# A change to a kernel

A Trainium2 kernel in raw Bass. Each change is traced through the code before it is run; then its result is given, and at the end why.

## The inputs

From the reference program:

~~~python
D_MODEL = 1024
BATCH = 1
SEQ = 256
DEPTH = 2
EPS = 1e-6
MLA_HEADS = 8
MLA_Q_LORA = 256
MLA_KV_LORA = 128
MLA_NOPE = 128
MLA_ROPE = 64
MLA_V = 128
MLA_QK = MLA_NOPE + MLA_ROPE
MLA_IN = MLA_Q_LORA + MLA_KV_LORA + MLA_ROPE
ROPE_THETA = 10000.0
Q_BLOCK = 128
MLSTM_HEADS = 8
MLSTM_V = D_MODEL // MLSTM_HEADS
MLSTM_QK = MLSTM_V // 2
MLSTM_QK_TOT = MLSTM_HEADS * MLSTM_QK
MLSTM_V_TOT = MLSTM_HEADS * MLSTM_V
MLSTM_IN = 2 * MLSTM_QK_TOT + MLSTM_V_TOT + D_MODEL + 2 * MLSTM_HEADS
MLSTM_CHUNK = 64
CONV_W = 4
GATE_CAP = 15.0
D_FF = 7 * D_MODEL // 2
N_EXPERTS = 8
TOP_K = 2
N_EVEN = (DEPTH + 1) // 2
N_ODD = DEPTH // 2
GRID_W = 64
HEAD_DIM = 64
ATT_Q_HEADS = 8
ATT_KV_HEADS = 2
ATT_Q_W = ATT_Q_HEADS * HEAD_DIM
ATT_KV_W = ATT_KV_HEADS * HEAD_DIM
HY_WIDTH = 512
HY_ORDER = 2
HY_BANDS = 16
HY_EMB = 1 + 2 * HY_BANDS
HY_FFN = 64
HY_FAST_DECAY = 0.3
HY_SLOW_DECAY = 1.5
HY_TARGET = 1e-2
GLA_HEADS = 4
GLA_DK = 64
GLA_DV = 128
GLA_RANK = 16
GLA_NORMALIZER = 16.0
def setup_inputs(seed=0):
    out = dict(first_inputs(seed))
    for name, value in second_inputs(seed + 1).items():
        if name != "x":
            out[name + "_2"] = value
    return out
def setup_inputs(seed=0):
    import zlib
    import numpy as np
    out = dict(_drawn_inputs(seed))
    spreads = {}
    factors = {'ln_mix_2': 2.943,
     'attn_qnorm_2': 8.0,
     'attn_knorm_2': 8.0,
     'hy_b1_2': 4.5,
     'hy_b2_2': 3.09,
     'hy_b3_2': 2.774,
     'hy_freq_2': 7.449,
     'gla_b_lr_2': 2.712,
     'gla_onorm_2': 6.929,
     'ln_x_2': 8.0,
     'ln_mem_2': 8.0,
     'x_qnorm_2': 8.0,
     'x_knorm_2': 8.0,
     'ln_mlp_2': 3.54}
    for name, (base, spread) in spreads.items():
        noise = np.random.default_rng([zlib.crc32(name.encode()), seed]).standard_normal(out[name].shape)
        drawn = base * np.exp(spread * noise) if base else spread * noise
        out[name] = jnp.asarray(drawn.astype(out[name].dtype))
    for name, factor in factors.items():
        out[name] = (out[name] * factor).astype(out[name].dtype)
    return out
~~~

## The kernel

This version passes the check below. Parts that the changes do not touch are left out, as marked.

~~~python
import math
from contextlib import ExitStack, contextmanager
import numpy as np
import concourse.bass as bass
from concourse import mybir
F32 = mybir.dt.float32
BF16 = mybir.dt.bfloat16
F32R = mybir.dt.float32r
I32 = mybir.dt.int32
U32 = mybir.dt.uint32
ALU = mybir.AluOpType
ACT = mybir.ActivationFunctionType
AX = mybir.AxisListType
P = 128
T = 256
TT = T // P
D = 1024
KD = D // P
EPS = 1e-6
# ... lines 20 to 22 left out
CAP = P
NE = 8
NJOB = NE + 4
UNIT = 256
NEG = -1e30
def constants():
    c = {}
    eye = np.eye(P, dtype=np.float32)
# ... lines 31 to 42 left out
    c["rot16"] = rotation(16)
    for g in range(2):
        e = np.zeros((P, P), np.float32)
        e[64 * g + i % 64, i] = 1.0
# ... lines 47 to 53 stand in the diff
    sel = np.zeros((NJOB, NJOB, P), np.float32)
    sel[np.arange(NJOB), np.arange(NJOB), :] = 1.0
    c["row_select"] = sel.reshape(NJOB, -1)
    c["earlier"] = (i[:, None] < i[None, :]).astype(np.float32)
# ... lines 58 to 75 left out
    cs = np.stack([np.cos(a), np.sin(a)])
# ... lines 77 to 83 left out
        self.kt, self.cols = ap.shape[1], ap.shape[2]
        self.loads = loads or [(lambda t: t, ap)]
class Stream:
# ... lines 87 to 108 left out
    def weights(self, w, cols, parts=1):
        for c in range(0, w.shape[1], cols):
            self.add(Slab(w[:, c:min(c + cols, w.shape[1])].rearrange("(k p) n -> p k n", p=P), parts))
def program(nc, A, out):
# ... lines 113 to 119 left out
        def vector(self, f):
            f(nc.vector)
# ... lines 122 to 126 left out
    def stage(*names):
# ... lines 128 to 137 left out
    def sb(c, name, shape, dt=F32):
        return c.enter_context(nc.sbuf_tensor(f"{name}_{nc.next_id()}", shape, dt))
    class Steps:
        def __init__(self, engine, sem):
            self.engine, self.sem, self.n = engine, sem, 0
        def did(self, inst):
            self.n += 1
            inst.then_inc(self.sem, 1)
            return self.n
        def settle(self, n=None):
            self.engine.wait_ge(self.sem, self.n if n is None else n)
    with ctx:
        ctx.enter_context(nc.allow_non_contiguous_dma(reason="small vectors"))
        ps = ctx.enter_context(nc.psum_tensor("ps", [P, 8, 512], F32))
# ... lines 152 to 157 left out
        w_hi = sb(ctx, "w_hi", [P, NHI, 2048], F32R)
        xh = sb(ctx, "x_hi", [P, KD, T], F32R)
        xl = sb(ctx, "x_lo", [P, KD, T], F32R)
# ... lines 161 to 167 stand in the diff
        zeros = sb(ctx, "zeros", [P, 512], BF16)
        junk = sb(ctx, "junk", [P, 8])
        eye = K["eye"]
        landed = [nc.alloc_semaphore(name=f"slab_landed{s}", num=100 + s) for s in range(NSLOT)]
        w_hi_done, w_lo_done, w_used, x_in, eye_in, early_in, rows_in, late_in, memory_in, spectra_in, spectra_out, cleared, routed_in = (
# ... lines 173 to 175 left out
        def bank(b):
            return ps[:, b, :]
        def flat(x):
            return x.rearrange("p a n -> p (a n)")
        def wide(x, n):
            return x.unsqueeze(1).broadcast_to([P, n, x.shape[1]])
        stream = Stream()
        cursor = {"next": 0, "hi": 0, "lo": 0}
        def rows(w):
# ... lines 185 to 198 left out
        for s in range(2):
# ... lines 200 to 204 left out
                return lambda t: t[:, k, 512:768].rearrange("p (h n) -> p h n", h=4)
            stream.add(Slab(w, 3, loads=[(nope_part(k), heads[:, k, :, 0:128]) for k in range(2)] + [(rope_part(k), heads[:, k, :, 128:192]) for k in range(2)]))
# ... lines 207 to 213 stand in the diff
        spectra_dram = [[nc.dram_tensor(f"spectra_{l}_{o}", (P, 2048), F32).ap() for o in range(2)] for l in range(2)]
        stream.start_section()
# ... lines 216 to 284 left out
        def linear(srcs, items, extra=(), pool=None, hooks={}, side_banks=0):
# ... lines 286 to 292 left out
            NB = 8 - side_banks - (1 if normed and side_banks == 0 else 0)
# ... lines 294 to 435 left out
            def f(engine, b, more):
                src = b[:, 0:dst.shape[1] * dst.shape[2]].rearrange("p (a n) -> p a n", a=dst.shape[1])
                return nc.vector.tensor_copy(dst, src)
            return f
        def scale_to(dst, rs):
            def f(engine, b, more):
                m = dst.shape[1]
                return nc.vector.tensor_tensor(dst, b[:, 0:m * T].rearrange("p (a n) -> p a n", a=m), wide(rs[:, :], m), ALU.mult)
            return f
        def scale_rows_to(dst, rcol):
            def f(engine, b, more):
                w = dst.shape[2]
                return nc.vector.tensor_tensor(dst, b[:, 0:TT * w].rearrange("p (t n) -> p t n", t=TT), rcol[:, :].unsqueeze(2).broadcast_to([P, TT, w]), ALU.mult)
            return f
        def add_to(dst):
            def f(engine, b, more):
                return nc.vector.tensor_tensor(dst, dst, b.rearrange("p (a n) -> p a n", a=dst.shape[1]), ALU.add)
            return f
        def fm(cols, out_, engine="dve"):
            return ("fm", cols, None, engine, out_)
        def tm(lo, width, out_, engine="dve"):
# ... lines 457 to 462 stand in the diff
            with ExitStack() as c, stage("squared", "summed", "shifted", "rooted", "inverted", "scaled") as \
                    (block, squared, summed, shifted, rooted, inverted, scaled):
                sq = squares or [sb(c, "squares", [P, part[0].shape[1], T]) for part in parts]
# ... lines 466 to 473 left out
                def _(act):
                    for i, (src, groups, mat, width, gain, dst) in enumerate(parts):
                        act.activation(sq[i][:, :, :], src, ACT.Square).then_inc(squared, 1)
# ... lines 477 to 505 left out
        def transposes(items, needs=None):
# ... lines 507 to 522 left out
                def _(act):
                    for g in range(0, len(items), 2):
                        act.wait_ge(turned, g + 1)
                        dst, b = outs(g)
                        act.activation(dst, b, ACT.Copy).then_inc(act_out, 1)
# ... lines 528 to 537 left out
                def _(pe):
                    for k in range(n):
                        pe.matmul(bank(k)[:, 0:T], rot[:, :], src[:, k, :], start=True, stop=True).then_inc(swapped, 1)
# ... lines 541 to 554 left out
                def _(pe):
                    for i, (m, src, dst) in enumerate(pairs):
                        pe.matmul(bank(i)[:, 0:T], m, src, start=True, stop=True).then_inc(made, 1)
                @block.vector
                def _(dve):
                    for i, (m, src, dst) in enumerate(pairs):
                        dve.wait_ge(made, i + 1)
                        dve.tensor_copy(dst, bank(i)[:, 0:T]).then_inc(outed, 1)
        def attention(heads, scale, causal, qs=None):
# ... lines 564 to 621 left out
                                op = dve.tensor_tensor(s[:, q, q * P:(q + 1) * P], s[:, q, q * P:(q + 1) * P], K["causal_add"][:, :], ALU.add)
# ... lines 623 to 698 left out
                rs = sb(c, "root", [P, T])
# ... lines 700 to 798 left out
        def experts(gate, up, down, routed, after):
            RJ, RB, CB, htm_hi, htm_lo, jobs, row_number, col_number = routed
            W, G, NS, R, KH = 512, 7, 7, 6, 4
# ... lines 802 to 874 left out
                        def weights(i, kt):
                            pe.wait_ge(lo_done, SLABS * j + i + 1)
                            return (x.rearrange("p (k n) -> p k n", k=kt) for x in (his[i % R], low[i % NS]))
# ... lines 878 to 1031 left out
                    def _(pe):
                        for t in range(4):
                            pe.matmul(bank(t)[:, 0:T], wlr[:, t // 2, t % 2 * P:(t % 2 + 1) * P], lr[:, :], start=True, stop=True).then_inc(made, 1)
# ... lines 1035 to 1174 left out
                            dve.tensor_tensor(am[:, j % 3, :], bank(j % 3)[:, 0:2 * P], K["gla_keep"][:, :], ALU.mult).then_inc(masked, 1)
                    @block.scalar
                    def _(act):
                        for j, (h, tt) in enumerate(U):
                            act.wait_ge(summed, j + 1)
                            act.activation(o[:, h, tt * P:(tt + 1) * P], bank(3 + j % 3)[:, 0:P], ACT.Copy).then_inc(outed, 1)
# ... lines 1181 to 1183 left out
                    def _(dve):
                        dve.tensor_tensor(flat(og[:, :, :]), flat(og[:, :, :]), flat(o[:, :, :]), ALU.mult).then_inc(gated, 1)
# ... lines 1186 to 1197 left out
                        def _(pool):
                            pool.memset(h2[64:65, :, :], 1.0).then_inc(one, 1)
# ... lines 1200 to 1230 left out
                sc = sb(c, "scale", [P, 512])
# ... lines 1232 to 1366 left out
                def _(act):
                    for o in range(2):
                        act.wait_ge(turned, o + 1)
                        act.activation(u[:, 0, :], turn_bank(o, 0), ACT.Copy).then_inc(act_out, 1)
# ... lines 1371 to 1406 left out
        def layer(l):
# ... lines 1408 to 1410 left out
            with ExitStack() as c:
                oa, oh_, og = (sb(c, n, [P, 4, T]) for n in ("o_attn", "o_hyena", "o_gla"))
                rs, rcol = sb(c, "root", [P, T]), sb(c, "root_column", [P, TT])
                x = Source(res[:, :, :], gain=gain_of("ln_mix", 8 * l), width=D, rs=rs, rcol=rcol)
                with ExitStack() as c1:
                    hc = sb(c1, "hy_convolved", [P, 12, T])
                    with ExitStack() as c2:
                        hy = sb(c2, "hy", [P, 12, T + 2])
                        def pad(pool):
                            pool.memset(hy[:, :, 0:1], 0.0).then_inc(cleared, 1)
# ... lines 1421 to 1427 stand in the diff
                                        act.activation(hc[:, k, :], hy[:, k, 0:T], ACT.Copy, scale=hconv(0, k)).then_inc(more["first_tap"], 1)
# ... lines 1429 to 1435 stand in the diff
                                        for k in (2 * j, 2 * j + 1):
                                            if t == 1:
                                                dve.wait_ge(more["first_tap"], k + 1)
                                            else:
                                                dve.wait_ge(more["second_tap"], k + 1)
                                            dve.scalar_tensor_tensor(out=hc[:, k, :], in0=hy[:, k, t:t + T], scalar=hconv(t, k), in1=hc[:, k, :],
                                                                     op0=ALU.mult, op1=ALU.add).then_inc(more["second_tap" if t == 1 else "convolved"], 1)
                            return f
                        hooks = {}
# ... lines 1445 to 1451 left out
                with ExitStack() as c1:
# ... lines 1453 to 1455 left out
                    with ExitStack() as c2:
                        aq, av = sb(c2, "aq", [P, 5, T]), sb(c2, "av", [P, TT, P])
                        def open_gate(k):
                            def f(act, more):
                                act.activation(og[:, 2 * k:2 * k + 2, :], og[:, 2 * k:2 * k + 2, :], ACT.Silu).then_inc(more["gate_open"], 1)
                            return f
                        items = pairs_of(0, [scale_to(aq[:, 0:2, :], rs), scale_to(aq[:, 2:4, :], rs)])
# ... lines 1463 to 1470 left out
                        with ExitStack() as c3:
                            turn_q, turn_k = sb(c3, "turn_q", [P, P]), sb(c3, "turn_k", [P, P])
                            cos_q, cos_k = sb(c3, "cos_q", [P, T]), sb(c3, "cos_k", [P, T])
                            sq = sb(c3, "squares", [P, 5, T])
# ... lines 1475 to 1479 left out
                                    dve.tensor_scalar(turn_[:, :], K["rot16"][:, :], vector(g, l), None, ALU.mult).then_inc(more["tables"], 1)
                                    dve.tensor_scalar(cos_[:, :], axial_cos, vector(g, l), None, ALU.mult).then_inc(more["tables"], 1)
                            def side_square(first, n, evicted):
                                def f(act, more):
                                    act.wait_ge(more["emptied"], evicted)
                                    act.activation(sq[:, first:first + n, :], aq[:, first:first + n, :], ACT.Square).then_inc(more["squared"], 1)
# ... lines 1486 to 1551 left out
                tmp = sb(c, "gated", [P, 2, 2, T])
# ... lines 1553 to 1580 left out
            with ExitStack() as c:
                q, k_, v = sb(c, "q", [P, 8, T]), sb(c, "k", [P, 8, T]), sb(c, "v", [P, TT, D])
                qs = sb(c, "q_scale", [P, TT, 4])
                rs, rs_m, rcol_m = sb(c, "root", [P, T]), sb(c, "root_memory", [P, T]), sb(c, "root_memory_column", [P, TT])
                with ExitStack() as c1:
# ... lines 1586 to 1632 left out
                    def side_shift_k(h):
                        def f(dve, more):
# ... lines 1635 to 1637 left out
                            dve.tensor_scalar(rk[:, h % 2, :], bank(7)[:, h % 2 * T:(h % 2 + 1) * T], 1.0 / 256, EPS, ALU.mult, ALU.add).then_inc(more["shifted_k"], 1)
                        return f
                    def side_root_k(h):
                        def f(act, more):
                            act.wait_ge(more["shifted_k"], h + 1)
                            act.activation(rk[:, h % 2, :], rk[:, h % 2, :], ACT.Sqrt).then_inc(more["rooted_k"], 1)
                        return f
                    def side_scale_k(h):
                        def f(dve, more):
                            dve.wait_ge(more["rooted_k"], h + 1)
                            dve.reciprocal(rk[:, h % 2, :], rk[:, h % 2, :]).then_inc(more["inverted_k"], 1)
                            dve.wait_ge(more["inverted_k"], h + 1)
                            dve.wait_ge(more["gained"], 1)
                            for k in range(2):
# ... lines 1652 to 1662 stand in the diff
                        hooks["pe", h + 3] = side_sum_q(h)
                    hooks["dve", 7] = side_scale_q
                    hooks["act", 6] = side_square(k_, 0, 4)
                    hooks["act", 7] = both(side_root_q, side_square(k_, 1, 5))
# ... lines 1667 to 1691 left out
        where = {}
# ... lines 1693 to 1718 left out
        vectors = sb(ctx, "vectors", [P, 3, P])
# ... lines 1720 to 1727 left out
        def vector(name, i, n=1, rows_=P):
            r = where[name] + i
            return vectors[0:rows_, which[name], r:r + n]
        def gain_of(name, first):
            return lambda k: vector(name, first + k)
        with ExitStack() as c:
            cos = sb(c, "cos", [P, T])
            sin = sb(c, "sin", [P, T])
            K["row_select"] = sb(c, "row_select", list(CONST["row_select"].shape))
            K["earlier"] = sb(c, "earlier", list(CONST["earlier"].shape))
            row_table = sb(c, "row_table", [P, 3, P])
# ... lines 1739 to 1767 left out
                    def _(pool):
                        pool.memset(row_table[:, :, :], 0.0).then_inc(cleared, 1)
                        pool.memset(ones[:, :], 1.0).then_inc(set_, 1)
                        pool.memset(zeros[:, :], 0.0).then_inc(set_, 1)
# ... lines 1772 to 1801 left out
                        st.did(dve.tensor_scalar(ang[:, 1, :], posf[:, :], K["inv_freq"][:, 0:1], None, ALU.mult)); st.settle()
# ... lines 1803 to 1807 left out
            with ExitStack() as c1:
                lat = sb(c1, "latents", [P, 4, T])
                rs = sb(c1, "root", [P, T])
# ... lines 1811 to 1817 left out
                rs_q, rs_kv, rcol = sb(c1, "root_q", [P, T]), sb(c1, "root_kv", [P, T]), sb(c1, "root_column", [P, TT])
# ... lines 1819 to 1823 left out
                items = []
# ... lines 1825 to 1833 left out
                for h in range(8):
                    lo = h % 2 * 64
# ... lines 1836 to 1839 left out
            mlp(Source(res[:, :, :], gain=gain_of("norm_ffn", 0)), True, 3584)
            with ExitStack() as c1:
                NH = 8
# ... lines 1843 to 1971 stand in the diff
                RB = sb(cm, "rank_rows", [P, NJOB, T])
                CB = sb(cm, "share_rows", [P, NJOB, T])
# ... lines 1974 to 1977 left out
                    hn = sb(c1, "normed", [P, KD, T])
                    htm = sb(c1, "by_token", [P, TT, D])
# ... lines 1980 to 1985 left out
                        def _(act):
                            act.activation(htm_hi[:, :, :], htm[:, :, :], ACT.Copy).then_inc(hi, 1)
                        @block.vector
                        def _(dve):
                            dve.wait_ge(hi, 1)
                            dve.tensor_tensor(flat(htm_lo[:, :, :]), flat(htm[:, :, :]), flat(htm_hi[:, :, :]).bitcast(F32), ALU.subtract).then_inc(lo, 1)
# ... lines 1992 to 1998 left out
                        def _(pool):
                            pool.iota(number[:, :], [[1, NE]], base=0, channel_multiplier=0, allow_small_or_imprecise_dtypes=True).then_inc(numbered, 1)
                            pool.iota(row_number[:, :], [[1, CAP]], base=0, channel_multiplier=0, allow_small_or_imprecise_dtypes=True).then_inc(numbered, 1)
                            pool.iota(col_number[:, :], [[0, 1]], base=0, channel_multiplier=1, allow_small_or_imprecise_dtypes=True).then_inc(numbered, 1)
# ... lines 2003 to 2061 left out
                        def _(act):
                            act.wait_ge(differed, 2)
                            act.activation(gg[:, :, 1:2], gg[:, :, 0:1], ACT.Exp).then_inc(expd, 1)
# ... lines 2065 to 2075 left out
        with ExitStack() as c:
            w1s, w2s = sb(c, "hy_w1", [33, 2, 64]), sb(c, "hy_w2", [64, 2, 64])
            w3s = [sb(c, "hy_w3", [65, 2048]) for _ in range(2)]
            sp = nc.sync
            cm = ExitStack()
            m_tm = sb(cm, "m_tm", [P, TT, D])
            sp.dma_start(m_tm[:, :, :], A["mem_2"][0].rearrange("(t p) d -> p t d", p=P)).then_inc(memory_in, 16)
            loads = 0
            for name in ("hy_pos", "hy_window", "dft"):
                sp.dma_start(K[name][:, :], A["c_" + name]).then_inc(spectra_in, 16)
                loads += 1
            for l in range(2):
                for dst, src in ((w1s[:, l, :], A["hy_w1_2"][l]), (w2s[:, l, :], A["hy_w2_2"][l]), (w3s[l][0:64, :], A["hy_w3_2"][l]),
                                 (w3s[l][64:65, :], A["hy_b3_2"][l].rearrange("(a n) -> a n", a=1))):
                    sp.dma_start(dst, src).then_inc(spectra_in, 16)
                    loads += 1
# ... lines 2092 to 2098 stand in the diff
                    loads += 1
            for i in range(BEFORE_MOE + AHEAD, len(stream.slabs)):
                fetch(sp, i)
            with stage("cleared_") as (block, cleared_):
                @block.gpsimd
                def _(pool):
                    pool.memset(wlr_all[:, :, :, :], 0.0).then_inc(cleared, 1)
# ... lines 2106 to 2117 left out
                def _(act):
                    act.dma_start(out[0].rearrange("(t p) d -> p t d", p=P), y[:, :, :]).then_inc(stored, 16)
                    act.wait_ge(stored, 16)
REDUCE_STEPS = 6
def reduce_angle(dve, st, ang, turns, out):
    magic = 1.5 * 2.0 ** 23
    two_pi = 2 * math.pi
    c1 = float(np.float32(6.28125))
    c2 = float(np.float32(two_pi - c1))
    c2 = float(np.float32(np.round(c2 * 2 ** 20) / 2 ** 20))
# ... lines 2128 to 2130 left out
    st.did(dve.scalar_tensor_tensor(out=out, in0=turns, scalar=-c1, in1=ang, op0=ALU.mult, op1=ALU.add)); st.settle()
    st.did(dve.scalar_tensor_tensor(out=out, in0=turns, scalar=-c2, in1=out, op0=ALU.mult, op1=ALU.add)); st.settle()
    st.did(dve.scalar_tensor_tensor(out=out, in0=turns, scalar=-c3, in1=out, op0=ALU.mult, op1=ALU.add)); st.settle()
# ... lines 2134 to 2138 left out
    arrays, A = {}, {}
# ... lines 2140 to 2142 left out
        A[name] = nc.dram_tensor(f"in_{name}_dram", a.shape, mybir.dt.from_np(a.dtype), kind="ExternalInput").ap()
# ... lines 2144 to 2147 left out
~~~

## The check

Each version is built for the chip and then run in the instruction-level simulator with its race detector on. The run must end, and the outputs must be finite and agree with the reference within bounds. A version can fail by a data race, a semaphore race, a deadlock, NaN or inf, wrong values, a read of memory that it has not written, or a refusal by the build. The simulator fills memory that was never written with NaN and refuses most reads of bytes that still belong to an earlier tile. The race detector takes semaphore waits and drains, with what follows from them, as order. Queue order serves between TensorE's matmuls and transposes, except in the row-tile case below; on another engine it does not order a compute instruction's write after an earlier compute instruction's read, whatever the distance. It also counts as data races, when nothing orders them, two engines on one PSUM bank and 32-partition quadrant, reads included; two matmuls from different row tiles of one tiling mode into one bank and quadrant; and two Pool instructions in which different Q7 cores both read or both write the same 16 partitions, the cores being counted from each operand's start partition. A wait on an engine's compute instruction covers its earlier compute instructions. Most reads of SBUF or PSUM bytes last written under another tensor's name are refused, padding included.

## Change 1, to the kernel above

~~~diff
--- before.py
+++ after.py
@@ -47,7 +47,7 @@
         c[f"twice{g}"] = e
     c["causal_add"] = np.where(i[None, :] <= i[:, None], 0.0, NEG).astype(np.float32)
     t = np.arange(T)
-    c["keep_st"] = (i[:, None] <= i[None, :]).astype(np.float32)
+    c["later"] = np.where(i[:, None] <= t[None, :], 0.0, -NEG).astype(np.float32)
     same = i[:, None] // 64 == i[None, :] // 64
     c["gla_keep"] = np.stack([same & (i[:, None] <= i[None, :]), same & (i[:, None] > i[None, :])], 1).astype(np.float32).reshape(P, -1)
     c["chunk_start"] = np.tile((t % 64 != 0).astype(np.float32)[None, :], (P, 1))
@@ -161,7 +161,7 @@
         x_hi, x_lo = xh, xl
         res = sb(ctx, "res", [P, KD, T])
         K = {}
-        ALWAYS = ("eye", "blocks64", "rot32", "rot16", "twice0", "twice1", "causal_add", "keep_st", "gla_keep", "inv_freq")
+        ALWAYS = ("eye", "blocks64", "rot32", "rot16", "twice0", "twice1", "causal_add", "later", "gla_keep", "inv_freq")
         for name in ALWAYS:
             K[name] = sb(ctx, name, list(CONST[name].shape))
         ones = sb(ctx, "ones", [P, P])
@@ -207,7 +207,8 @@
         stream.weights(A["mla_w_kvb"][0], 2048, 8)
         stream.weights(A["mla_w_out"][0], 256)
         mlp_weights(A["ffn_w_gate"][0], A["ffn_w_up"][0], A["ffn_w_down"][0], 3584)
-        stream.weights(A["mlstm_w_in"][0], 256)
+        for lo, hi in ((0, 1024), (3072, 3088), (1024, 3072)):
+            stream.weights(A["mlstm_w_in"][0][:, lo:hi], 256)
         stream.weights(A["mlstm_w_out"][0], 256)
         stream.weights(A["moe_router"][0], NE)
         BEFORE_MOE = len(stream.slabs)
@@ -457,6 +458,11 @@
             return ("tm", lambda w, k: w[:, k, lo:lo + width], width, engine, out_)
         def pairs_of(src, dsts):
             return [(src, [fm([0, P], f)]) for f in dsts]
+        def both(*fs):
+            def f(engine, more):
+                for g in fs:
+                    g(engine, more)
+            return f
         def residual():
             return pairs_of(0, [add_to(res[:, k:k + 2, :]) for k in range(0, KD, 2)])
         def rmsnorm(parts, squares=None, means=None):
@@ -1421,7 +1427,7 @@
                             pool.memset(hy[:, :, T + 1:T + 2], 0.0).then_inc(cleared, 1)
                         def first_tap(*slabs):
                             def f(act, more):
-                                act.wait_ge(cleared, 4 + 2 * l)
+                                act.wait_ge(cleared, 6 + 2 * l)
                                 for j in slabs:
                                     act.wait_ge(more["emptied"], j + 1)
                                     for k in (2 * j, 2 * j + 1):
@@ -1429,7 +1435,7 @@
                             return f
                         def other_taps(*slabs):
                             def f(dve, more):
-                                dve.wait_ge(cleared, 4 + 2 * l)
+                                dve.wait_ge(cleared, 6 + 2 * l)
                                 for j in slabs:
                                     dve.wait_ge(more["emptied"], j + 1)
                                     for t in (1, 2):
@@ -1652,11 +1658,6 @@
                                 dve.scalar_tensor_tensor(out=k_[:, 2 * h + k, :], in0=k_[:, 2 * h + k, :], scalar=gain[:, k:k + 1], in1=rk[:, h % 2, :],
                                                          op0=ALU.mult, op1=ALU.mult).then_inc(more["scaled_k"], 1)
                         return f
-                    def both(*fs):
-                        def f(engine, more):
-                            for g in fs:
-                                g(engine, more)
-                        return f
                     hooks = {("dve", 0): side_gain}
                     for h in range(4):
                         hooks["act", h + 2] = side_square(q, h, h)
@@ -1843,129 +1844,205 @@
                 og = sb(c1, "out_gate", [P, 8, T])
                 v = sb(c1, "v", [P, TT, D])
                 qk = sb(c1, "qk", [P, 8, T])
-                gi, gf = sb(c1, "gi", [8, T]), sb(c1, "gf", [8, T])
                 gtm = sb(c1, "gates_by_token", [P, TT, 16])
                 rs, rcol = sb(c1, "root", [P, T]), sb(c1, "root_column", [P, TT])
-                one8 = sb(c1, "one8", [8, T])
-                bb = sb(c1, "bias15", [8, 2])
-                B_neg, u, M, em = (sb(c1, n, [8, T]) for n in ("B_neg", "u", "M", "em"))
+                W3 = T + P
+                gt = sb(c1, "weights", [P, NH, W3])
+                emT = sb(c1, "floor_by_token", [P, NH, TT])
                 gate_b = vector("gate_b", 0, 2, 8)
                 conv_w = lambda j, k: vector("conv_w", 8 * j + k)
                 with ExitStack() as c2:
                     raw = sb(c2, "qk_raw", [P, 8, 3 + T])
-                    def pad(pool):
-                        pool.memset(raw[:, :, 0:3], 0.0)
+                    one8 = sb(c2, "one8", [8, T])
+                    bb = sb(c2, "bias15", [8, 2])
+                    B_neg, u, M, em = (sb(c2, n, [8, T]) for n in ("B_neg", "u", "M", "em"))
+                    uT = sb(c2, "u_by_token", [P, NH, TT])
+                    sel = K["row_select"][0:8, 0:8 * P].rearrange("p (h n) -> p h n", h=8)
+                    def prepare(pool):
+                        pool.memset(raw[:, :, 0:3], 0.0).then_inc(cleared, 1)
+                        pool.memset(one8[:, :], 1.0).then_inc(cleared, 1)
                     x = Source(res[:, :, :], gain=gain_of("norm_mix", 8), width=D, rs=rs, rcol=rcol)
                     items = pairs_of(0, [scale_to(raw[:, 2 * k:2 * k + 2, 3:3 + T], rs) for k in range(4)])
+                    items.append((0, [tm(0, 16, scale_rows_to(gtm[:, :, :], rcol))]))
                     items += [(0, [tm(0, 256, scale_rows_to(v[:, :, k * 256:(k + 1) * 256], rcol))]) for k in range(4)]
                     def open_gate(k):
                         def f(act, more):
                             act.activation(og[:, 2 * k:2 * k + 2, :], og[:, 2 * k:2 * k + 2, :], ACT.Sigmoid).then_inc(more["gate_open"], 1)
                         return f
                     items += [(0, [fm([0, P], scale_to(og[:, 2 * k:2 * k + 2, :], rs))], open_gate(k)) for k in range(4)]
-                    items.append((0, [tm(0, 16, scale_rows_to(gtm[:, :, :], rcol))]))
-                    linear([x], items, ("gate_open",), pad)
-                    transposes([([(gtm[:, t, 0:8], t * P) for t in range(TT)], gi[:, :]), ([(gtm[:, t, 8:16], t * P) for t in range(TT)], gf[:, :]),
-                                ([(row_table[:, 1, :], 0)], vectors[:, 1, :]), ([(row_table[:, 2, :], 0)], vectors[:, 2, :])], (late_in, 16 * n_late_loads))
-                    with stage("conv_step", "convolved", "smooth", "step", "bias_ready", "tanhed", "forget", "last_scan", "floor") as \
-                            (block, conv_step, convolved, smooth, step, bias_ready, tanhed, forget, last_scan, floor):
-                        @block.vector
-                        def _(dve):
-                            st = Steps(dve, step)
-                            dve.tensor_scalar(bb[:, :], gate_b, 1.0 / 15.0, None, ALU.mult).then_inc(bias_ready, 1)
-                            st.did(dve.memset(one8[:, :], 1.0))
-                            cs = Steps(dve, conv_step)
-                            for j in range(4):
-                                for k in range(8):
-                                    src, acc = raw[:, k, j:j + T], qk[:, k, :]
-                                    if j == 0:
-                                        cs.did(dve.tensor_scalar(acc, src, conv_w(0, k), None, ALU.mult))
+                    def first_tap(s):
+                        def f(act, more):
+                            act.wait_ge(cleared, 3)
+                            act.wait_ge(more["emptied"], s + 1)
+                            for k in (2 * s, 2 * s + 1):
+                                act.activation(qk[:, k, :], raw[:, k, 0:T], ACT.Copy, scale=conv_w(0, k)).then_inc(more["tapped"], 1)
+                        return f
+                    def other_taps(s):
+                        def f(dve, more):
+                            dve.wait_ge(cleared, 3)
+                            for j in (1, 2, 3):
+                                for k in (2 * s, 2 * s + 1):
+                                    if j == 1:
+                                        dve.wait_ge(more["tapped"], k + 1)
                                     else:
-                                        cs.settle(8 * (j - 1) + k + 1)
-                                        inst = dve.scalar_tensor_tensor(out=acc, in0=src, scalar=conv_w(j, k), in1=acc, op0=ALU.mult, op1=ALU.add)
-                                        if j == 3:
-                                            inst.then_inc(convolved, 1)
-                                        else:
-                                            cs.did(inst)
-                            dve.wait_ge(forget, 2)
-                            st.settle()
-                            st.did(dve.tensor_tensor_scan(B_neg[:, :], one8[:, :], gf[:, :], 0.0, ALU.mult, ALU.add)); st.settle()
-                            st.did(dve.scalar_tensor_tensor(out=u[:, :], in0=gi[:, :], scalar=15.0, in1=B_neg[:, :], op0=ALU.mult, op1=ALU.add)); st.settle()
-                            st.did(dve.tensor_tensor_scan(M[:, :], one8[:, :], u[:, :], 0.0, ALU.mult, ALU.max)); st.settle()
-                            dve.tensor_tensor(em[:, :], B_neg[:, :], M[:, :], ALU.subtract).then_inc(last_scan, 1)
-                        @block.scalar
-                        def _(act):
-                            act.wait_ge(bias_ready, 1)
-                            act.activation(gf[:, :], gf[:, :], ACT.Tanh, bias=bb[:, 1:2], scale=1.0 / 15.0).then_inc(tanhed, 1)
-                            act.activation(gi[:, :], gi[:, :], ACT.Tanh, bias=bb[:, 0:1], scale=1.0 / 15.0).then_inc(tanhed, 1)
-                            act.wait_ge(tanhed, 2)
-                            act.activation(gf[:, :], gf[:, :], ACT.Exp, scale=-15.0).then_inc(forget, 1)
-                            act.wait_ge(forget, 1)
-                            act.activation(gf[:, :], gf[:, :], ACT.Ln, bias=1.0).then_inc(forget, 1)
-                            act.wait_ge(last_scan, 1)
-                            act.activation(em[:, :], em[:, :], ACT.Exp).then_inc(floor, 1)
-                            for k in range(8):
-                                act.wait_ge(convolved, k + 1)
-                                act.activation(qk[:, k, :], qk[:, k, :], ACT.Silu, bias=vector("conv_b", k)).then_inc(smooth, 1)
+                                        dve.wait_ge(more["convolved"], 6 * s + 2 * (j - 2) + k % 2 + 1)
+                                    dve.scalar_tensor_tensor(out=qk[:, k, :], in0=raw[:, k, j:j + T], scalar=conv_w(j, k), in1=qk[:, k, :],
+                                                             op0=ALU.mult, op1=ALU.add).then_inc(more["convolved"], 1)
+                        return f
+                    def smooth(s):
+                        def f(act, more):
+                            for k in (2 * s, 2 * s + 1):
+                                act.wait_ge(more["convolved"], 6 * s + 4 + k % 2 + 1)
+                                act.activation(qk[:, k, :], qk[:, k, :], ACT.Silu, bias=vector("conv_b", k)).then_inc(more["smooth"], 1)
+                        return f
+                    def turn_gates(pe, more):
+                        pe.wait_ge(more["emptied"], 5)
+                        for i in range(2):
+                            for t in range(TT):
+                                mm = pe.transpose(bank(6)[0:8, i * T + t * P:i * T + (t + 1) * P], gtm[:, t, 8 * i:8 * i + 8], eye[:, :])
+                        pe.wait_ge(late_in, 16 * n_late_loads)
+                        for i in (1, 2):
+                            mm = pe.transpose(bank(5)[:, i * P:(i + 1) * P], row_table[:, i, :], eye[:, :])
+                        mm.then_inc(more["swapped"], 1)
+                    def bias(dve, more):
+                        dve.tensor_scalar(bb[:, :], gate_b, 1.0 / 15.0, None, ALU.mult).then_inc(more["bias_ready"], 1)
+                    def cap_gates(act, more):
+                        act.wait_ge(more["bias_ready"], 1)
+                        act.wait_ge(more["swapped"], 1)
+                        act.activation(M[:, :], bank(6)[0:8, T:2 * T], ACT.Tanh, bias=bb[:, 1:2], scale=1.0 / 15.0).then_inc(more["capped"], 1)
+                        act.activation(u[:, :], bank(6)[0:8, 0:T], ACT.Tanh, bias=bb[:, 0:1], scale=1.0 / 15.0).then_inc(more["capped"], 1)
+                        act.wait_ge(more["capped"], 1)
+                        act.activation(em[:, :], M[:, :], ACT.Exp, scale=-15.0).then_inc(more["forget"], 1)
+                        act.wait_ge(more["forget"], 1)
+                        act.activation(em[:, :], em[:, :], ACT.Ln, bias=1.0).then_inc(more["forget"], 1)
+                        act.activation(vectors[:, 1:3, :], bank(5)[:, P:3 * P].rearrange("p (a n) -> p a n", a=2), ACT.Copy).then_inc(more["capped"], 1)
+                    def scans(dve, more):
+                        st = Steps(dve, more["step"])
+                        dve.wait_ge(cleared, 3)
+                        dve.wait_ge(more["forget"], 2)
+                        dve.wait_ge(more["capped"], 2)
+                        st.did(dve.tensor_tensor_scan(B_neg[:, :], one8[:, :], em[:, :], 0.0, ALU.mult, ALU.add)); st.settle()
+                        st.did(dve.scalar_tensor_tensor(out=u[:, :], in0=u[:, :], scalar=15.0, in1=B_neg[:, :], op0=ALU.mult, op1=ALU.add)); st.settle()
+                        st.did(dve.tensor_tensor_scan(M[:, :], one8[:, :], u[:, :], 0.0, ALU.mult, ALU.max)); st.settle()
+                        st.did(dve.tensor_tensor(em[:, :], B_neg[:, :], M[:, :], ALU.subtract))
+                    def floors(act, more):
+                        act.wait_ge(more["step"], 4)
+                        act.activation(em[:, :], em[:, :], ACT.Exp).then_inc(more["floor"], 1)
+                    def spread_half(i):
+                        def f(pe, more):
+                            if i == 0:
+                                pe.wait_ge(more["floor"], 1)
+                                pe.wait_ge(more["capped"], 3)
+                                for n, row in enumerate((u, em)):
+                                    for t in range(TT):
+                                        pe.transpose(bank(7)[:, 16 * n + 8 * t:16 * n + 8 * t + 8], row[:, t * P:(t + 1) * P], eye[0:8, 0:8])
+                            else:
+                                pe.wait_ge(more["margin"], 8)
+                            for h in range(4 * i, 4 * i + 4):
+                                mm = pe.matmul(bank(5 + h % 4 // 2)[:, h % 2 * T:(h % 2 + 1) * T], sel[:, h, :], M[:, :], start=True, stop=True)
+                            mm.then_inc(more["spread"], 1)
+                        return f
+                    def margins(i):
+                        def f(dve, more):
+                            dve.wait_ge(more["spread"], i + 1)
+                            if i == 0:
+                                for n, col in enumerate((uT, emT)):
+                                    dve.tensor_copy(col[:, :, :].rearrange("p h t -> p t h"), bank(7)[:, 16 * n:16 * n + 16].rearrange("p (t h) -> p t h", t=TT)).then_inc(more["by_token"], 1)
+                                dve.wait_ge(more["by_token"], 2)
+                            for h in range(4 * i, 4 * i + 4):
+                                rows = bank(5 + h % 4 // 2)[:, h % 2 * T:(h % 2 + 1) * T]
+                                dve.scalar_tensor_tensor(out=gt[:, h, 0:T], in0=rows, scalar=uT[:, h, 0:1], in1=K["later"][:, :],
+                                                         op0=ALU.subtract, op1=ALU.max).then_inc(more["margin"], 1)
+                                dve.scalar_tensor_tensor(out=gt[:, h, T:W3], in0=rows[:, P:T], scalar=uT[:, h, 1:2], in1=K["later"][:, 0:P],
+                                                         op0=ALU.subtract, op1=ALU.max).then_inc(more["margin"], 1)
+                        return f
+                    def decays(i):
+                        def f(act, more):
+                            act.wait_ge(more["margin"], 8 * i + 8)
+                            act.activation(gt[:, 4 * i:4 * i + 4, :], gt[:, 4 * i:4 * i + 4, :], ACT.Exp, scale=-1.0).then_inc(more["decayed"], 1)
+                        return f
+                    hooks = {("dve", 0): bias, ("pe", 5): turn_gates, ("dve", 7): scans, ("act", 8): floors, ("pe", 8): spread_half(0), ("dve", 9): margins(0),
+                             ("act", 10): decays(0), ("pe", 10): spread_half(1), ("dve", 11): margins(1), ("act", 12): decays(1)}
+                    hooks["act", 2], hooks["act", 3] = first_tap(0), first_tap(1)
+                    hooks["act", 4], hooks["act", 5] = both(smooth(0), first_tap(2)), both(smooth(1), first_tap(3))
+                    hooks["act", 6], hooks["act", 7] = both(smooth(2), cap_gates), smooth(3)
+                    for s in range(4):
+                        hooks["dve", 3 + s] = other_taps(s)
+                    linear([x], items, ("gate_open", "tapped", "convolved", "smooth", "swapped", "bias_ready", "capped", "forget", "step", "floor", "spread", "by_token",
+                                        "margin", "decayed"), prepare, hooks=hooks, side_banks=3)
                 hh = sb(c1, "h", [P, 8, T])
                 with ExitStack() as c2:
-                    Mb, Eb, dn = (sb(c2, n, [P, 8, T]) for n in ("margin_rows", "floor_rows", "denominator"))
-                    uT = sb(c2, "u_col", [P, TT, 8])
-                    sel = K["row_select"][0:8, 0:8 * P].rearrange("p (h n) -> p h n", h=8)
-                    spread([(sel[:, h, :], M[:, :], Mb[:, h, :]) for h in range(8)])
-                    spread([(sel[:, h, :], em[:, :], Eb[:, h, :]) for h in range(8)])
-                    transposes([([(u[:, t * P:(t + 1) * P], 0)], uT[:, t, :]) for t in range(TT)])
-                    W3 = T + P
-                    gt = sb(c2, "weights", [P, 8, W3])
-                    keep = K["keep_st"][:, 0:P]
-                    with stage("margin", "decayed", "kept", "scored", "weighted", "summed", "absolute", "bounded", "inverted", "normed") as \
-                            (block, margin, decayed, kept, scored, weighted, summed, absolute, bounded, inverted, normed):
+                    hs = sb(c2, "h_by_token", [P, NH, TT, P])
+                    sq = sb(c2, "square", [P, P])
+                    sums, den, root = (sb(c2, n, [P, NH, TT]) for n in ("square_sums", "denominator", "root"))
+                    with stage("scored", "weighted", "summed", "squared", "step", "rooted", "scaled", "turned", "out") as \
+                            (block, scored, weighted, summed, squared, step, rooted, scaled, turned, outed):
+                        def mean(h):
+                            return bank(h // 2)[:, h % 2 * T:(h % 2 + 1) * T].rearrange("p (t n) -> p t n", t=TT)
                         @block.tensor
                         def _(pe):
-                            for h in range(NH):
+                            def score(h):
+                                if h >= 3:
+                                    pe.wait_ge(weighted, h - 2)
                                 lo = h % 2 * 64
                                 q_, k_ = qk[lo:lo + 64, h // 2, :], qk[lo:lo + 64, 4 + h // 2, :]
-                                pe.matmul(bank(h)[:, 0:T], k_[:, 0:P], q_, start=True, stop=True)
-                                pe.matmul(bank(h)[:, T:W3], k_[:, P:T], q_[:, P:T], start=True, stop=True).then_inc(scored, 1)
+                                pe.matmul(bank(5 + h % 3)[:, 0:T], k_[:, 0:P], q_, start=True, stop=True)
+                                pe.matmul(bank(5 + h % 3)[:, T:W3], k_[:, P:T], q_[:, P:T], start=True, stop=True).then_inc(scored, 1)
+                            def mix(h):
+                                pe.wait_ge(weighted, h + 1)
+                                blocks = [(0, gt[:, h, 0:P], 0, True, True), (1, gt[:, h, P:T], 0, True, False), (1, gt[:, h, T:W3], 1, False, True)]
+                                for t, w, kt, first, last in blocks:
+                                    pe.matmul(bank(4)[:, 2 * h + t:2 * h + t + 1], w, ones[:, 0:1], start=first, stop=last)
+                                for t, w, kt, first, last in blocks:
+                                    mm = pe.matmul(mean(h)[:, t, :], w, v[:, kt, h * P:(h + 1) * P], start=first, stop=last)
+                                mm.then_inc(summed, 1)
+                            for i in range(NH + 2):
+                                if i < NH:
+                                    score(i)
+                                if i >= 2:
+                                    mix(i - 2)
                             for h in range(NH):
-                                pe.wait_ge(weighted, h + 1)
-                                for dst, lhs in ((bank(h)[:, 0:T], lambda kt: v[:, kt, h * P:(h + 1) * P]), (bank(h)[:, T:2 * T], lambda kt: ones[:, :])):
-                                    pe.matmul(dst, lhs(0), gt[:, h, 0:T], start=True, stop=True)
-                                    mm = pe.matmul(dst[:, P:T], lhs(1), gt[:, h, T:W3], start=False, stop=True, skip_group_check=True)
-                                mm.then_inc(summed, 1)
+                                pe.wait_ge(scaled, h // 2 + 1)
+                                for t in range(TT):
+                                    mm = pe.transpose(bank(4 + h // 2)[:, h % 2 * T + t * P:h % 2 * T + (t + 1) * P], hs[:, h, t, :], eye[:, :])
+                                mm.then_inc(turned, 1)
                         @block.vector
                         def _(dve):
                             for h in range(NH):
-                                dve.tensor_scalar(gt[:, h, 0:T], Mb[:, h, :], uT[:, 0, h:h + 1], 0.0, ALU.subtract, ALU.max).then_inc(margin, 1)
-                                dve.tensor_scalar(gt[:, h, T:W3], Mb[:, h, P:T], uT[:, 1, h:h + 1], 0.0, ALU.subtract, ALU.max).then_inc(margin, 1)
+                                dve.wait_ge(scored, h + 1)
+                                dve.scalar_tensor_tensor(out=gt[:, h, :], in0=bank(5 + h % 3)[:, 0:W3], scalar=64 ** -0.5, in1=gt[:, h, :],
+                                                         op0=ALU.mult, op1=ALU.mult).then_inc(weighted, 1)
+                            st = Steps(dve, step)
+                            dve.wait_ge(summed, NH)
+                            st.did(dve.tensor_copy(flat(root[:, :, :]), bank(4)[:, 0:2 * NH])); st.settle()
+                            st.did(dve.scalar_tensor_tensor(out=flat(den[:, :, :]), in0=flat(root[:, :, :]), scalar=-1.0, in1=flat(root[:, :, :]),
+                                                            op0=ALU.mult, op1=ALU.max)); st.settle()
+                            st.did(dve.tensor_tensor(flat(den[:, :, :]), flat(den[:, :, :]), flat(emT[:, :, :]), ALU.max)); st.settle()
+                            st.did(dve.tensor_tensor(flat(den[:, :, :]), flat(den[:, :, :]), flat(den[:, :, :]), ALU.mult)); st.settle()
+                            st.did(dve.tensor_scalar(flat(den[:, :, :]), flat(den[:, :, :]), EPS, None, ALU.mult)); st.settle()
+                            dve.wait_ge(squared, NH * TT)
+                            st.did(dve.scalar_tensor_tensor(out=flat(root[:, :, :]), in0=flat(sums[:, :, :]), scalar=1.0 / P, in1=flat(den[:, :, :]),
+                                                            op0=ALU.mult, op1=ALU.add)); st.settle()
+                            dve.wait_ge(rooted, 1)
+                            st.did(dve.reciprocal(flat(root[:, :, :]), flat(root[:, :, :]))); st.settle()
+                            for n in range(NH // 2):
+                                r = root[:, 2 * n:2 * n + 2, :].rearrange("p h t -> p (h t)")
+                                dve.tensor_tensor(hs[:, 2 * n:2 * n + 2].rearrange("p h t n -> p (h t) n"), bank(n).rearrange("p (a n) -> p a n", a=4),
+                                                  r.unsqueeze(2).broadcast_to([P, 4, P]), ALU.mult).then_inc(scaled, 1)
                             for h in range(NH):
-                                dve.wait_ge(decayed, h + 1)
-                                dve.tensor_tensor(gt[:, h, 0:P], gt[:, h, 0:P], keep, ALU.mult).then_inc(kept, 1)
-                                dve.tensor_tensor(gt[:, h, T:W3], gt[:, h, T:W3], keep, ALU.mult).then_inc(kept, 1)
-                                dve.wait_ge(scored, h + 1)
-                                dve.wait_ge(kept, 2 * h + 2)
-                                dve.scalar_tensor_tensor(out=gt[:, h, :], in0=bank(h)[:, 0:W3], scalar=64 ** -0.5, in1=gt[:, h, :],
-                                                         op0=ALU.mult, op1=ALU.mult).then_inc(weighted, 1)
-                            for h in range(NH):
-                                dve.wait_ge(absolute, h + 1)
-                                dve.tensor_tensor(dn[:, h, :], dn[:, h, :], Eb[:, h, :], ALU.max).then_inc(bounded, 1)
-                                dve.wait_ge(bounded, h + 1)
-                                dve.reciprocal(dn[:, h, :], dn[:, h, :]).then_inc(inverted, 1)
-                                dve.wait_ge(inverted, h + 1)
-                                dve.tensor_tensor(hh[:, h, :], bank(h)[:, 0:T], dn[:, h, :], ALU.mult).then_inc(normed, 1)
+                                dve.wait_ge(turned, h // 2 * 2 + 2)
+                                dve.scalar_tensor_tensor(out=hh[:, h, :], in0=bank(4 + h // 2)[:, h % 2 * T:(h % 2 + 1) * T], scalar=vector("head_norm", h),
+                                                         in1=og[:, h, :], op0=ALU.mult, op1=ALU.mult).then_inc(outed, 1)
                         @block.scalar
                         def _(act):
                             for h in range(NH):
-                                act.wait_ge(margin, 2 * h + 2)
-                                act.activation(gt[:, h, :], gt[:, h, :], ACT.Exp, scale=-1.0).then_inc(decayed, 1)
-                            for h in range(NH):
-                                act.wait_ge(summed, h + 1)
-                                act.activation(dn[:, h, :], bank(h)[:, T:2 * T], ACT.Abs).then_inc(absolute, 1)
-                rmsnorm([(hh[:, :, :], [[k] for k in range(8)], ones, 128, gain_of("head_norm", 0), hh)])
-                with stage("gated") as (block, gated):
-                    @block.vector
-                    def _(dve):
-                        dve.tensor_tensor(flat(hh[:, :, :]), flat(hh[:, :, :]), flat(og[:, :, :]), ALU.mult).then_inc(gated, 1)
+                                act.wait_ge(summed, h // 2 * 2 + 2)
+                                for t in range(TT):
+                                    if h + t:
+                                        act.wait_ge(squared, TT * h + t)
+                                    act.activation(sq[:, :], mean(h)[:, t, :], ACT.Square, accum_out=sums[:, h, t:t + 1]).then_inc(squared, 1)
+                            act.wait_ge(step, 6)
+                            act.activation(flat(root[:, :, :]), flat(root[:, :, :]), ACT.Sqrt).then_inc(rooted, 1)
                 linear([Source(hh[:, :, :])], residual())
             with ExitStack() as cm:
                 RJ = sb(cm, "rank_by_pass", [P, TT, NJOB])
@@ -2092,7 +2169,7 @@
             for name in ("axial_cos", "axial_sin", "chunk_start", "idft"):
                 sp.dma_start(K[name][:, :], A["c_" + name]).then_inc(spectra_in, 16)
                 loads += 1
-            sp.wait_ge(cleared, 2)
+            sp.wait_ge(cleared, 4)
             for l in range(2):
                 for d in range(2):
                     sp.dma_start(wlr_all[16 * d:16 * d + 16, l, d, :], A["gla_w_lr_2"][l, d]).then_inc(spectra_in, 16)
~~~

### Trace

1. Hunks in order.
 - `keep_st` [P,128] becomes `later` [P,256], 0 or 1e30, and `ALWAYS` is renamed to match.
 - `mlstm_w_in` is streamed as columns 0:1024, 3072:3088, 1024:3072.
 - `both` moves to the outer scope.
 - Hyena waits on `cleared` go from `4 + 2 * l` to `6 + 2 * l`.
 - The mLSTM projection gains hooks for taps, gates, scans and decays, with `side_banks=3` and banks 5 to 7. `gt` and `emT` now live in c1.
 - The recurrence puts means in banks 0-3, sums in bank 4, scores in banks 5-7. Transposes then go to banks 4-7.
 - `sp.wait_ge(cleared, 2)` becomes 4.

2. Slabs against items. 1024/256 = 4 slabs, then one of 16 columns, then 2048/256 = 8, so 13. The items are 4 qk pairs, one gate item `tm(0, 16, ...)`, 4 of `v`, 4 of `og`: also 13, in the same column order (v at 1024, og at 2048). The count before was 12 + 1, so `BEFORE_MOE` is unchanged. Closed.

3. `cleared`. The row_table memset gives 1; `prepare` gives 2 and 3; the `wlr_all` memset gives 4; each hyena layer adds two. Layer 0 waits for 6 and layer 1 for 8. The taps wait for 3, which covers the raw padding and `one8`. All the printed increments are from Pool. The printed counts agree.

4. Convolution counts. `tapped` reaches k+1 after the first tap of k. For s=0, `convolved` is 1,2 (j=1), 3,4 (j=2), 5,6 (j=3). j=2 waits for 1 or 2, j=3 for 3 or 4, smooth for 5 or 6. For s=3 the base is 18: j=3 waits 21 or 22, smooth 23 or 24. Does DVE read `raw` behind its own eviction without a wait? ACT waits `emptied` s+1 before tapping, and DVE waits `tapped`, so the eviction is covered.

5. Gates. PE waits `emptied` 5, so item 4 (`gtm`) has landed. Four transposes [128,8] to [8,128] fill bank 6; two more fill bank 5 columns 128:384. The single `swapped` is on the last, and the Trainium skill states that matmuls complete in program order. ACT puts forget gates in `M` (columns T:2T, bias 1) and input gates in `u` (bias 0), as before. `em` waits `capped` 1 for M, then `forget` 1 for Ln. DVE waits `forget` 2 and `capped` 2. `M` is overwritten by the third scan step only after its Exp read, covered by `forget` 2. Each in-place step is settled; `floors` waits `step` 4.

6. Are vector tables 1 and 2 needed before they are written? Taps now read conv_w before ACT writes `vectors[:, 1:3, :]`, and `bias` reads gate_b early. Which table holds these names is in left-out lines. Table 0 already serves `norm_mix` and `norm_ffn` before this point; the printed lines show no fault, and this stays a risk. PE's earlier `late_in` wait is also only as safe as the unseen issue order of those loads.

7. Spread and margins. PE waits `floor` 1 and `capped` 3, so banks 5 and 6 have been read out before being rewritten. u and em transposes [8,128] to [128,8] go to bank 7 at 16n+8t; four K=8 matmuls go to banks 5 and 6. The second half waits `margin` 8, the last read of the first half. DVE waits `by_token` 2 before reading `uT`. Each margin instruction has one PSUM tensor, one SBUF tensor and a [P,1] scalar: legal, since the Trainium skill allows a VectorE instruction at most one PSUM tensor input. `uT` via "p (t h)" matches the 16n+8t+h layout.
 The mask: the max of margin and `later` gives max(margin,0) where source ≤ target, 1e30 elsewhere; Exp with scale -1 yields 0. Columns 128:256 against source block 0 are all unmasked, as required; T:W3 uses `later[:, 0:P]`. `decays` waits 8 then 16 and touches heads 0-3, then 4-7.

8. Can the hooks form a cycle? act 2 needs eviction 0; dve 3 needs act 2; act 4 needs dve 3 and eviction 2. act 5 needs dve 4 and eviction 3. pe 5 needs eviction 4; act 6 needs pe 5 and dve 5; dve 7 needs act 6; act 8 needs dve 7; pe 8 needs act 8; dve 9 needs pe 8; act 10 and pe 10 need dve 9; dve 11 needs pe 10; act 12 needs dve 11. Every edge goes to a lower index except pe 5 to eviction 4 (lower item) and pe 8 to act 8, whose own needs are lower. No cycle whether a hook stands before or after its item, provided the left-out loop advances item by item. The last key, 12, exists among 13 items.

9. The side banks. `NB` is 8-3 = 5, so evictions use 0-4 if main banks start at 0. The norm's statistics bank is in left-out code, but the side work begins after `emptied` 5, by which time rs has been used.

10. Recurrence, scores. Score h uses bank 5+h%3; h=3 waits `weighted` 1, h=7 waits 5, exactly the previous reader. Heads 0 and 3 are different row tiles in bank 5; the `weighted` chain orders them. Consecutive heads use different banks.
 Accumulation: could the `start` of one column destroy another's sum? In bank 4 column 2h is complete before column 2h+1 starts, and its two matmuls are adjacent there. A `start` clears bits, not data, by the Trainium skill. The same holds for each 128-column piece of banks 0-3.

11. Readers. ACT squares bank h//2 after `summed` reaches both heads: h=0 waits 2, h=7 waits 8. `sq` reuse waits `TT * h + t`. DVE reads bank 4 after `summed` 8, and banks 0-3 after `squared` 16, hence never with ACT or PE in that bank. Transposes into bank 4+h//2 wait `scaled`; DVE's bank 4 copy and score reads precede that on DVE. DVE reads bank 4 again after `turned` 2, both heads in it, and bank 7 after 8.

12. Arithmetic. With y the raw mean, (y/d)/sqrt(mean((y/d)^2)+eps) = y/sqrt(mean(y^2)+eps d^2). d = max(|sum|, em); `emT`, `sums`, `root` and bank 4 all run (h t). Steps are copy 1, abs 2, max 3, square 4, eps 5, sum 6; ACT waits `step` 6. d is at least about exp(-15), so eps d^2 is near 1e-19 and does not underflow. Bank n viewed as four 128-wide pieces matches the (h t) order of `hs`. Transposed output is feature by token, as `hh` needs. Every `sums` element gets its own `accum_out` write before it is read.

13. Late constants and space. `row_select` is read by PE, and `later` is read by DVE after `spread`; what covers their loads is in left-out lines. `gt` adds 12 KiB to the projection, while the old recurrence held three 8 KiB row buffers plus `gt`; the full total cannot be formed.

14. No fault was found in the printed lines. The riskiest new access is PE's rewriting of side banks 5 and 6 in the middle of the projection; `pe.wait_ge(more["capped"], 3)` and `pe.wait_ge(more["margin"], 8)` close it. What remains is unseen placement of vectors and late loads. The forecast is a pass.

Verdict before the run: it passes the check (chance of passing: 77 in 100).

### Result

The version passed the check. It also gave the right result on a Trainium2 chip.

## Why change 1 passed

A near version failed with a data race:

~~~text
PsumBankConflict: PSUM bank conflict (core 0): Activation READ(ps) and the earlier PE WRITE(ps) both use PSUM bank 0, partitions 0-31, and nothing orders them: the earlier instruction is PE instruction #3216 and engine Activation is only synchronized with PE instructions through #3208.
Prior Instruction I-5087 :  PE Matmult out=[dt.float32@ps_set+384:[[4096, 128], [1, 128]]] in=[dt.float32@v_4043_set+1152:[[2048, 128], [1, 128]], dt.float32@weights_4048_set+640:[[3072, 128], [1, 128]]] start_tensor_calc=False stop_tensor_calc=True tile_size=(128, 128) tile_position=(0, 0)  update:S[summed_5058]++1
[cut]
~~~

From that version to this one:

~~~diff
--- before.py
+++ after.py
@@ -2031,5 +2031,5 @@
                                                   r.unsqueeze(2).broadcast_to([P, 4, P]), ALU.mult).then_inc(scaled, 1)
                             for h in range(NH):
-                                dve.wait_ge(turned, h + 1)
+                                dve.wait_ge(turned, h // 2 * 2 + 2)
                                 dve.scalar_tensor_tensor(out=hh[:, h, :], in0=bank(4 + h // 2)[:, h % 2 * T:(h % 2 + 1) * T], scalar=vector("head_norm", h),
                                                          in1=og[:, h, :], op0=ALU.mult, op1=ALU.mult).then_inc(outed, 1)
@@ -2037,5 +2037,5 @@
                         def _(act):
                             for h in range(NH):
-                                act.wait_ge(summed, h + 1)
+                                act.wait_ge(summed, h // 2 * 2 + 2)
                                 for t in range(TT):
                                     if h + t:
~~~

The weakest place is the first reading of the weighted means. `mean(h)` puts two heads into one bank, `bank(h // 2)`, so when head 0 is finished the tensor engine still has head 1 to write there. The Scalar engine then squares `mean(h)[:, t, :]`. Disjoint columns do not help: the check counts two engines on one PSUM bank and quadrant as a race, and the Trainium skill's PSUM page says such an overlap collides on the chip.

The line that keeps it right is `act.wait_ge(summed, h // 2 * 2 + 2)`: heads 0 and 1 wait for 2, heads 6 and 7 for 8, so both writers of the bank have finished.

The near version waited for `h + 1`. Its message names Activation reading bank 0 while PE #3216 is unordered. That matmul writes column 384, which is head 1 with t = 1 (256 + 128), reads `v` at 1024 + 128 = 1152 and the weights at 384 + 256 = 640, and is the one that increments `summed`. Activation was synchronized only through #3208. Between the ends of `mix(0)` and `mix(1)` the code issues two matmuls of `score(3)` and six of `mix(1)`, eight in all, which is exactly the gap. The read is therefore, very likely, head 0's, after a wait for 1.

The trace in hindsight. Step 11 decided it: it gave the wait as reaching "both heads", 2 for head 0 and 8 for head 7, which is the protection the near run shows. Step 14 ranked the rewriting of banks 5 and 6 as riskier; no run shows a fault there.

Step 8 is false in one detail: "except pe 5 to eviction 4". Index 4 is below 5, so that is no exception; among the edges listed, the only one not going to a lower index is pe 8 to act 8.

Steps 6, 8, 9 and 13 rested on left-out lines: the table placement, the loop in `linear`, the statistics bank, and what covers the load of `row_select`. The pass settles these doubts for this run, the space total included.

To carry over. When a change packs two heads' results into one PSUM bank, check that another engine's first read of that bank waits for the last write of both heads, not only for the head it reads, or that the other head's writes wait for that read.
